# A change to a kernel

A Trainium2 kernel in Tile for eight cores. Each change is traced through the code before it is run; then its result is given, and at the end why.

## The inputs

From the reference program:

~~~python
D_MODEL = 1024
BATCH = 1
SEQ = 2048
DEPTH = 1
POOL_WIDTH = D_MODEL
POOL_GROUPS = 4
POOL_GROUP_WIDTH = POOL_WIDTH // POOL_GROUPS
POOL_WINDOWS = (2, 4, 8, 16)
GLA_HEADS = 4
GLA_KEY_WIDTH = D_MODEL // 2
GLA_VALUE_WIDTH = D_MODEL
GLA_HEAD_K = GLA_KEY_WIDTH // GLA_HEADS
GLA_HEAD_V = GLA_VALUE_WIDTH // GLA_HEADS
GLA_GATE_RANK = 16
GLA_GATE_NORMALIZER = 16.0
GLA_CHUNK = 64
N_BRANCHES = 2
RMS_EPS = 1e-6
IN_SPLITS = (POOL_WIDTH, POOL_WIDTH, GLA_KEY_WIDTH, GLA_KEY_WIDTH, GLA_VALUE_WIDTH, GLA_VALUE_WIDTH, GLA_GATE_RANK, GLA_GATE_RANK, D_MODEL, D_MODEL)
IN_WIDTH = sum(IN_SPLITS)
kernel_name = "hybrid_pool_gla_gated_block"
_drawn_inputs = setup_float32
def setup_float32(seed: int = 0) -> dict:
    key = jax.random.key(0)
    ks = jax.random.split(key, 20)
    def nrm(k, shape, scale):
        return jax.random.normal(k, shape, jnp.float32) * scale
    L = DEPTH
    return {
        "x": nrm(ks[0], (BATCH, SEQ, D_MODEL), 1.0),
        "c": nrm(ks[1], (BATCH, D_MODEL), 1.0),
        "w_ada": nrm(ks[2], (L, D_MODEL, 3 * D_MODEL), 0.5 * D_MODEL ** -0.5),
        "b_ada": nrm(ks[3], (L, 3 * D_MODEL), 0.02),
        "g_pre": 1.0 + nrm(ks[4], (L, D_MODEL), 0.02),
        "g_post": 1.0 + nrm(ks[5], (L, D_MODEL), 0.02),
        "w_in": nrm(ks[6], (L, D_MODEL, IN_WIDTH), D_MODEL ** -0.5),
        "pool_w": nrm(ks[7], (L, POOL_GROUPS, POOL_GROUP_WIDTH, POOL_GROUP_WIDTH), POOL_GROUP_WIDTH ** -0.5),
        "pool_scale": 1.0 + nrm(ks[8], (L, POOL_WIDTH), 0.02),
        "gk_up_fwd": nrm(ks[9], (L, GLA_GATE_RANK, GLA_KEY_WIDTH), GLA_GATE_RANK ** -0.5),
        "gk_bias_fwd": nrm(ks[10], (L, GLA_KEY_WIDTH), 0.02),
        "gk_up_bwd": nrm(ks[11], (L, GLA_GATE_RANK, GLA_KEY_WIDTH), GLA_GATE_RANK ** -0.5),
        "gk_bias_bwd": nrm(ks[12], (L, GLA_KEY_WIDTH), 0.02),
        "gla_norm_g": 1.0 + nrm(ks[13], (L, GLA_HEAD_V), 0.02),
        "w_proj_pool": nrm(ks[14], (L, POOL_WIDTH, D_MODEL), POOL_WIDTH ** -0.5),
        "w_proj_gla": nrm(ks[15], (L, GLA_VALUE_WIDTH, D_MODEL), GLA_VALUE_WIDTH ** -0.5),
        "w_out": nrm(ks[16], (L, D_MODEL, D_MODEL), D_MODEL ** -0.5),
    }
def setup_float32(seed=0):
    import zlib
    import numpy as np
    out = dict(_drawn_inputs(seed))
    spreads = {}
    factors = {'g_pre': 5.643,
     'g_post': 22.443,
     'pool_scale': 26.478,
     'gk_bias_fwd': 64.0,
     'gk_bias_bwd': 64.0,
     'gla_norm_g': 64.0}
    for name, (base, spread) in spreads.items():
        noise = np.random.default_rng([zlib.crc32(name.encode()), seed]).standard_normal(out[name].shape)
        drawn = base * np.exp(spread * noise) if base else spread * noise
        out[name] = jnp.asarray(drawn.astype(out[name].dtype))
    for name, factor in factors.items():
        out[name] = (out[name] * factor).astype(out[name].dtype)
    return out
def setup_inputs():
    return {k: jnp.asarray(v).astype(jnp.bfloat16) for k, v in setup_float32(0).items()}
~~~

## The kernel

This version passes the check below.

~~~python
import numpy as np
import concourse.bass as bass
from concourse import mybir
from concourse.libnrt import ArmIdentity
from concourse.kernels.custom_comms.operand import get_peer_info
F32 = mybir.dt.float32
BF = mybir.dt.bfloat16
U8 = mybir.dt.uint8
ALU = mybir.AluOpType
AF = mybir.ActivationFunctionType
ET = mybir.EngineType
GROUPS = [list(range(8))]
D = 1024
KT = 8
T = 256
WINDOWS = (2, 4, 8, 16)
O_PIN, O_PG, O_Q, O_K, O_V, O_GG, O_LF, O_LB, O_BP, O_BG = 0, 1024, 2048, 2560, 3072, 4096, 5120, 5136, 5152, 6176
PIECES = ((0, 0, 128), (1, 0, 64), (1, 64, 64))
GROUPED = (((1, 2, 4), (3, 5), (6, 7)), ((1,), (4, 5), (2, 6), (3, 7)), ((1,), (4, 5), (2, 6), (3, 7)))
SEM_OF = tuple({q: 4 * i + j for j, qs in enumerate(g) for q in qs} for i, g in enumerate(GROUPED))
LO, HI, ALL = slice(0, 512), slice(512, 1024), slice(0, 1024)
def sent_columns(i, q):
    return (LO, HI) if i == 2 and q in (2, 3, 6, 7) else (ALL,)
HT_ORDER = (0, 1, 6, 4, 2, 3, 7, 5)
SYNC = mybir.DependencyInfo(mybir.DependencyClass.Sync, mybir.DependencyReason.DATA)
def input_shard_spec():
    eight = ("core_a", "core_b", "hbm")
    return {"x": (None, eight, None), "c": (None, eight), "w_ada": (None, eight, None)}
def _edge_tables():
    tab = np.zeros((8, 4 * 16 + 16), dtype=np.float32)
    for r in range(8):
        for g, w in enumerate(WINDOWS):
            for e in range(16):
                pos = r * T + (e if e < 8 else T - 16 + e)
                cnt = min(pos + w // 2, 8 * T) - max(pos - w // 2, 0)
                tab[r, g * 16 + e] = w / cnt
        if r > 0:
            tab[r, 64 + r - 1] = 1.0
        if r < 7:
            tab[r, 72 + r + 1] = 1.0
    return tab
def kernel(tc, ins, outs):
    nc = tc.nc
    PE, ACT, DVE, POOL, SP = nc.tensor, nc.scalar, nc.vector, nc.gpsimd, nc.sync
    out = outs[0][0] if len(outs[0].shape) == 3 else outs[0][:, :]
    x = ins["x"][0]
    w_in = ins["w_in"][0].rearrange("(k p) n -> p k n", p=128)
    edge_dram = nc.inline_tensor(_edge_tables(), name="edge_tab")
    from contextlib import ExitStack
    es = ExitStack()
    with es:
        const = es.enter_context(tc.sbuf_pool(name="const", bufs=1))
        wpool = es.enter_context(tc.sbuf_pool(name="wpool", bufs=9))
        work = es.enter_context(tc.sbuf_pool(name="work", bufs=1))
        tmp = es.enter_context(tc.sbuf_pool(name="tmp", bufs=2))
        psum = es.enter_context(tc.psum_pool(name="psum", bufs=1))
        es.enter_context(tc.manual_schedule())
        def mm_ps(shape, dt=F32, name="mm"):
            return psum.tile(shape, dt, tag="mm", bufs=6, name=name)
        def aux_ps(shape, dt=F32, name="aux"):
            return psum.tile(shape, dt, tag="aux", bufs=2, name=name)
        ACT.preload_act_table_set("natural_log_exp_and_others")
        xt = const.tile([128, 2, D], BF, name="xt")
        SP.dma_start(out=xt[:, 0, :], in_=x[0:128, :])
        stage_c = const.tile([1, 128], BF, name="stage_c")
        SP.dma_start(out=stage_c[:], in_=ins["c"][:, :])
        SP.dma_start(out=xt[:, 1, :], in_=x[128:256, :])
        wada = work.tile([128, 3 * D], BF, tag="wada", name="wada")
        bada = const.tile([24, 128], BF, name="bada")
        def load_ada(c):
            return SP.dma_start(out=wada[:, c * D:(c + 1) * D], in_=ins["w_ada"][0][:, c * D:(c + 1) * D])
        load_ada(0)
        SP.dma_start(out=bada[:], in_=ins["b_ada"][0].rearrange("(j p) -> j p", p=128))
        load_ada(1)
        stage = const.tile([18, 128], BF, name="stage")
        SP.dma_start(out=stage[0:8, :], in_=ins["g_pre"][0].rearrange("(r f) -> r f", f=128))
        ones = const.tile([128, 128], BF, name="ones")
        DVE.memset(ones[:], 1.0)
        warm = const.tile([128, 512], BF, name="warm")
        DVE.memset(warm[:], 0.5)
        ident = const.tile([128, 128], BF, name="ident")
        POOL.affine_select(ident[:], ones[:], pattern=[[-1, 128]], compare_op=ALU.is_equal, fill=0.0, base=0, channel_multiplier=1)
        eighth = const.tile([24, 24], BF, name="eighth")
        DVE.tensor_scalar_mul(eighth[:], ident[0:24, 0:24], 0.125)
        epsc = const.tile([128, 1], F32, name="epsc")
        DVE.memset(epsc[:], 1e-6)
        ss = const.tile([128, 5], F32, name="ss")
        rstd = const.tile([128, 3], F32, name="rstd")
        pair = const.tile([128, 128], F32, name="pair")
        pair_b = const.tile([128, 128], BF, name="pair_b")
        mean_w = const.tile([128, 128], BF, name="mean_w")
        DVE.memset(mean_w[:], 1.0 / 256.0)
        wlr = const.tile([128, KT, 32], BF, name="wlr")
        lr = const.tile([128, 2, 128], BF, name="lr")
        DVE.memset(lr[:], 1.0)
        lrT = const.tile([128, T], BF, name="lrT")
        gup = const.tile([128, 256], BF, name="gup")
        SP.dma_start(out=wlr[:], in_=w_in[:, :, O_LF:O_LF + 32])
        def load(key, c0, t=None):
            t = wpool.tile([128, KT, 256], BF, tag="w", name=f"{key}{c0}") if t is None else t
            return t, SP.dma_start(out=t[:] , in_=ins[key][0].rearrange("(k p) n -> p k n", p=128)[:, :, c0:c0 + 256])
        def loads(key, c0, n):
            return [load(key, c0 + 256 * i)[0] for i in range(n)]
        wk = loads("w_in", O_K, 1)
        def gate_weights(d, what, n, row):
            for i in range(2):
                r0 = 64 * i + 32 * d + row
                SP.dma_start(out=gup[r0:r0 + n, :], in_=what[:, 256 * i:256 * i + 256])
        def gate_bias(d):
            gate_weights(d, ins[("gk_bias_fwd", "gk_bias_bwd")[d]], 1, 16)
        gate_weights(0, ins["gk_up_fwd"][0], 16, 0)
        gate_weights(1, ins["gk_up_bwd"][0], 16, 0)
        gate_bias(0)
        wps = mm_ps([128, 512], name="wps")
        def spin(n, cols=512):
            for _ in range(n):
                PE.matmul(wps[:, 0:cols], lhsT=ones[:], rhs=warm[:, 0:cols], start=True, stop=True)
        xT = [mm_ps([128, 4, 128], name=f"xT{j}") for j in range(4)]
        xn = work.tile([128, KT, T], BF, tag="asT", name="xn")
        diag = const.tile([128, 2, 128], BF, name="diag")
        junk = work.tile([128, 512], BF, name="junk")
        junk2 = work.tile([128, D], BF, tag="y1", name="junk2")
        bias = const.tile([128, 2], F32, name="bias")
        def x_squares(m):
            ACT.activation(junk[:, 0:512], xt[:, m, 0:512], AF.Square, accum_out=ss[:, 2 * m:2 * m + 1])
            DVE.scalar_tensor_tensor(junk2[:, 0:512], xt[:, m, 512:1024], 1.0, xt[:, m, 512:1024], op0=ALU.mult, op1=ALU.mult, accum_out=ss[:, 2 * m + 1:2 * m + 2])
            DVE.tensor_scalar(bias[:, m:m + 1], ss[:, 2 * m + 1:2 * m + 2], 1.0 / D, 1e-6, op0=ALU.mult, op1=ALU.add)
        def x_stats(m):
            ACT.activation(rstd[:, m:m + 1], ss[:, 2 * m:2 * m + 1], AF.Ln, scale=1.0 / D, bias=bias[:, m:m + 1])
            ACT.activation(rstd[:, m:m + 1], rstd[:, m:m + 1], AF.Exp, scale=-0.5)
        def x_transpose(m):
            for k in range(KT):
                PE.matmul(xT[2 * m + k // 4][:, k % 4, :], lhsT=xt[:, m, k * 128:(k + 1) * 128], rhs=diag[:, m, :], start=True, stop=True)
        def x_evac(m, engs):
            for half, eng in enumerate(engs):
                dst, src = xn[:, 4 * half:4 * half + 4, m * 128:(m + 1) * 128], xT[2 * m + half][:]
                if eng is ACT:
                    ACT.copy(dst, src)
                else:
                    DVE.tensor_copy(dst, src)
        ada = const.tile([128, 8, 16], F32, name="ada")
        seg = work.tile([128, 16, 65], F32, tag="p1", name="seg")
        g16 = [work.tile([128, 2, 16, 65], F32, tag=f"g16{d}", name=f"g16{d}") for d in range(2)]
        la = [g[:, 0] for g in g16]
        cum = [g[:, 1] for g in g16]
        tri_f = tmp.tile([128, 4, 128], BF, tag="tm1", bufs=5, name="tri_f")
        tri = const.tile([128, 4, 128], U8, name="tri")
        with tc.collective(replica_groups=GROUPS, shared_outs=[ada[:]], sems=1) as cc:
            POOL.memset(seg[:], 1.0)
            POOL.memset(seg[:, :, 0:1], 0.0)
            POOL.memset(la[0][:, :, 64:65], 0.0)
            POOL.memset(la[1][:, :, 0:1], 0.0)
            POOL.memset(tri_f[:], 1.0)
            POOL.affine_select(tri_f[:], tri_f[:], pattern=[[0, 4], [1, 128]], compare_op=ALU.is_ge, fill=0.0, base=0, channel_multiplier=-1)
            POOL.tensor_copy(tri[:], tri_f[:])
            for c in range(2):
                POOL.tensor_add(pair_b[:, 64 * c:64 * c + 64], ident[:, 0:64], ident[:, 64:128])
                POOL.tensor_copy(pair[:, 64 * c:64 * c + 64], ident[:, 0:64])
                POOL.tensor_add(pair[:, 64 * c:64 * c + 64], pair[:, 64 * c:64 * c + 64], ident[:, 64:128])
            spin(4)
            cps = aux_ps([128, 1], name="cps")
            PE.matmul(cps[:], lhsT=stage_c[:], rhs=ones[0:1, 0:1], start=True, stop=True)
            spin(4)
            x_squares(0)
            ce = const.tile([128, 1], F32, name="ce")
            ACT.activation(ce[:], cps[:], AF.Exp, scale=-1.0)
            x_stats(0)
            DVE.tensor_scalar_add(ce[:], ce[:], 1.0)
            DVE.reciprocal(ce[:], ce[:])
            sc = const.tile([128, 1], BF, name="sc")
            DVE.tensor_mul(sc[:], ce[:], cps[:])
            x_squares(1)
            x_stats(1)
            adaps = mm_ps([128, 16], name="adaps")
            def ada_columns(ps, j0, n):
                PE.matmul(ps[:], lhsT=bada[:], rhs=eighth[:, j0:j0 + n], start=True, stop=False)
                for j in range(n):
                    PE.matmul(ps[:, j:j + 1], lhsT=wada[:, (j0 + j) * 128:(j0 + j + 1) * 128], rhs=sc[:], start=False, stop=(j == n - 1))
            cols = const.tile([128, 18], F32, name="cols")
            for m in range(2):
                DVE.tensor_scalar_mul(diag[:, m, :], ident[:], rstd[:, m:m + 1])
            stps = aux_ps([128, 8], BF, name="stps")
            PE.transpose(stps[:], stage[0:8, :], ident[0:8, 0:8])
            DVE.tensor_copy(cols[:, 0:8], stps[:])
            ada_columns(adaps, 0, 16)
            x_transpose(0)
            x_transpose(1)
            ada_mine = const.tile([128, 16], F32, name="ada_mine")
            DVE.tensor_copy(ada_mine[:, 0:8], adaps[:, 0:8])
            ada_ready = DVE.scalar_tensor_tensor(ada_mine[:, 8:16], adaps[:, 8:16], 0.125, cols[:, 0:8], op0=ALU.add, op1=ALU.mult)
            (recv,) = cc.sems
            inc = cc.remote_dma_broadcast_einops(ada[:], ada_mine[:], remote_sem=recv, repeat="R p f -> S p R f")
            cc.wait_inc(recv, inc, acquire=[ada[:]])
        x_evac(0, (ACT, ACT))
        x_evac(1, (DVE, ACT))
        spin(3)
        ada_sum = const.tile([128, 16], F32, name="ada_sum")
        DVE.tensor_reduce(ada_sum[:], ada[:].rearrange("p r c -> p c r"), axis=mybir.AxisListType.X, op=ALU.add)
        shift, gs = ada_sum[:, 0:8], ada_sum[:, 8:16]
        hT = [const.tile([128, T], BF, name=f"hT{k}") for k in range(KT)]
        spin(2)
        for k in HT_ORDER:
            if k in (6, 7):
                ACT.activation(hT[k][:], xn[:, k, :], AF.Identity, bias=shift[:, k:k + 1], scale=gs[:, k:k + 1])
            else:
                eng = POOL if k in (4, 5) else DVE
                eng.tensor_scalar(hT[k][:], xn[:, k, :], gs[:, k:k + 1], shift[:, k:k + 1], op0=ALU.mult, op1=ALU.add)
        def own(k):
            return hT[k][:]
        def proj_pair(w, name):
            ps = mm_ps([128, 2, T], name=name)
            for i in range(2):
                for k in range(KT):
                    PE.matmul(ps[:, i, :], lhsT=w[:, k, i * 128:(i + 1) * 128], rhs=own(k), start=(k == 0), stop=(k == KT - 1))
            return ps
        t, dma = load("w_in", O_K + 256)
        tc.add_manual_dep(dma.ins, ada_ready.ins.name, SYNC, reason="the ada exchange goes first")
        wk.append(t)
        gate_bias(1)
        wpin = loads("w_in", O_PIN, 2)
        load_ada(2)
        wpin += loads("w_in", O_PIN + 512, 2)
        wv = loads("w_in", O_V, 4)
        edge = const.tile([128, 80], F32, name="edge")
        SP.dma_start(out=edge[:], in_=edge_dram[bass.ds(SP.partition_id(), 1), :].to_broadcast([128, 80]))
        SP.dma_start(out=stage[8:16, :], in_=ins["pool_scale"][0].rearrange("(r f) -> r f", f=128))
        SP.dma_start(out=stage[16:18, :], in_=ins["gla_norm_g"][0].rearrange("(r f) -> r f", f=128))
        wq = loads("w_in", O_Q, 2)
        ada_dram = nc.dram_tensor("gate_row", [1, D], F32)
        gg = const.tile([128, D], F32, name="gg")
        lrps = [aux_ps([128, 32], name=f"lrps{m}") for m in range(2)]
        kps0 = [mm_ps([128, T], name=f"kps0{i}") for i in range(2)]
        for k in HT_ORDER:
            first, last = k == HT_ORDER[0], k == HT_ORDER[-1]
            for m in range(2):
                PE.matmul(lrps[m][:], lhsT=hT[k][:, m * 128:(m + 1) * 128], rhs=wlr[:, k, :], start=first, stop=last)
            PE.matmul(kps0[0][:], lhsT=wk[0][:, k, 0:128], rhs=own(k), start=first, stop=last)
        for m in range(2):
            ACT.copy(lr[:, m, :].rearrange("p (i d c) -> p i d c", i=2, d=2)[:, :, :, 0:16],
                     lrps[m][:].rearrange("p (d c) -> p d c", d=2).unsqueeze(1).to_broadcast([128, 2, 2, 16]))
        kT = work.tile([128, 4, T], BF, tag="ke", bufs=1, name="kT")
        qT = work.tile([128, 4, T], BF, name="qT")
        def gate_logits():
            z = [[mm_ps([128, 2, T], name=f"z{d}{i}") for i in range(2)] for d in range(2)]
            for j in range(2):
                for d in range(2):
                    for i in range(2):
                        rows = slice(64 * i + 32 * d, 64 * i + 32 * d + 17)
                        PE.matmul(z[d][i][:, j, :], lhsT=gup[rows, j * 128:(j + 1) * 128], rhs=lrT[rows, :], start=True, stop=True)
            return [[t[:].rearrange("p a b -> p (a b)") for t in zd] for zd in z]
        az1 = work.tile([128, 2, 512], F32, tag="p12", name="az1")
        def log_decay(d, zs):
            azs = [tmp.tile([128, 512], F32, tag="az", name="az") if d == 0 else az1[:, i] for i in range(2)]
            for az, z in zip(azs, zs):
                ACT.activation(az[:], z, AF.Abs)
            for az in azs:
                ACT.activation(az[:], az[:], AF.Exp, scale=-1.0)
            for az in azs:
                ACT.activation(az[:], az[:], AF.Ln, bias=1.0)
            for i, (az, z) in enumerate(zip(azs, zs)):
                z3, az3 = z.rearrange("p (c t) -> p c t", t=64), az[:].rearrange("p (c t) -> p c t", t=64)
                DVE.scalar_tensor_tensor(la[d][:, 8 * i:8 * i + 8, d:d + 64], z3, 0.0, az3, op0=ALU.min, op1=ALU.subtract)
        Dc = const.tile([128, 2, 4, 4], F32, name="Dc")
        fA = const.tile([128, 2, 4, 2], F32, name="fA")
        fB = const.tile([128, 2, 4, 2], F32, name="fB")
        D12 = const.tile([128, 2, 4], F32, name="D12")
        tot = const.tile([128, 2, 4], F32, name="tot")
        ebig = [l[:, :, 0:64] for l in la]
        esml = [c[:, :, 0:64] for c in cum]
        def scan(d):
            DVE.tensor_tensor_scan(cum[d].rearrange("p a b -> p (a b)"), seg[:].rearrange("p a b -> p (a b)"),
                                   la[d].rearrange("p a b -> p (a b)"), 0.0, op0=ALU.mult, op1=ALU.add)
        def recentre(d):
            halves = cum[d].rearrange("p (g e) t -> p g e t", e=2)
            POOL.tensor_tensor(halves[:, :, 0, 0:64], halves[:, :, 0, 0:64], halves[:, :, 0, 64:65].to_broadcast([128, 8, 64]), op=ALU.subtract)
        def exps(d):
            ACT.activation(Dc[:, d].rearrange("p h c -> p (h c)"), cum[d][:, :, 64], AF.Exp, scale=1.0 / 16)
            ACT.activation(ebig[d], cum[d][:, :, 0:64], AF.Exp, scale=-1.0 / 16)
            ACT.activation(esml[d], cum[d][:, :, 0:64], AF.Exp, scale=1.0 / 16)
        def factors(d, eng):
            eng.tensor_mul(D12[:, d], Dc[:, d, :, 1], Dc[:, d, :, 2])
            eng.tensor_copy(fA[:, d, :, 1], Dc[:, d, :, 3])
            eng.tensor_mul(fA[:, d, :, 0], D12[:, d], Dc[:, d, :, 3])
            eng.tensor_copy(fB[:, d, :, 0], Dc[:, d, :, 0])
            eng.tensor_mul(fB[:, d, :, 1], D12[:, d], Dc[:, d, :, 0])
            eng.tensor_mul(tot[:, d], fB[:, d, :, 1], Dc[:, d, :, 3])
        def big(name):
            return work.tile([128, 4, T], BF, name=name)
        def c16(t):
            return t[:].rearrange("p h (c t) -> p (h c) t", c=4)
        def g8(t):
            return t[:].rearrange("p h (m t) -> p (h m) t", m=2)
        def core_scale(eng, dst, src, f):
            eng.tensor_tensor(g8(dst), g8(src), f.rearrange("p h m -> p (h m)").unsqueeze(2).to_broadcast([128, 8, 128]), op=ALU.mult)
        A = [big(f"A{d}") for d in range(2)]
        B = [big(f"B{d}") for d in range(2)]
        A256 = [big(f"A256{d}") for d in range(2)]
        B256 = [big(f"B256{d}") for d in range(2)]
        Ae = [work.tile([128, 4, 128], BF, name=f"Ae{d}") for d in range(2)]
        Bs = [work.tile([128, 4, 128], BF, name=f"Bs{d}") for d in range(2)]
        def project_k(ps, w, i):
            for k in range(KT):
                PE.matmul(ps, lhsT=w[:, k, i * 128:(i + 1) * 128], rhs=own(k), start=(k == 0), stop=(k == KT - 1))
        project_k(kps0[1][:], wk[0], 1)
        for i in range(2):
            DVE.tensor_copy(kT[:, i, :], kps0[i][:])
        lrtp = aux_ps([128, T], BF, name="lrtp")
        for m in range(2):
            PE.transpose(lrtp[:, m * 128:(m + 1) * 128], lr[:, m, :], ident[:])
        ACT.copy(lrT[:], lrtp[:])
        kps1 = mm_ps([128, 2, T], name="kps1")
        project_k(kps1[:, 0, :], wk[1], 0)
        zs = gate_logits()
        project_k(kps1[:, 1, :], wk[1], 1)
        DVE.tensor_copy(kT[:, 2:4, :], kps1[:])
        log_decay(0, zs[0])
        scan(0)
        recentre(0)
        log_decay(1, zs[1])
        scan(1)
        rec = const.tile([128, 8, 260], BF, name="rec")
        S = const.tile([128, 8, 256], BF, name="S")
        near = work.tile([128, 8, 136], F32, name="near")
        states = es.enter_context(ExitStack())
        cc = states.enter_context(tc.collective(replica_groups=GROUPS, shared_outs=[near[:], rec[:], S[:]], sems=3))
        U = work.tile([128, 8, T + 16], F32, name="U")
        for g in range(4):
            ps = proj_pair(wpin[g], f"pin{g}")
            ACT.copy(U[:, 2 * g:2 * g + 2, 8:8 + T], ps[:])
            if g == 2:
                exps(0)
                gps = aux_ps([128, 8], name="gps")
                ada_columns(gps, 16, 8)
        recentre(1)
        ends = const.tile([128, 136], F32, name="ends")
        ACT.copy(ends[:, 128:136], gps[:])
        for e, lo in ((0, 8), (1, T)):
            POOL.tensor_copy(ends[:, 64 * e:64 * e + 64].rearrange("p (c t) -> p c t", t=8), U[:, :, lo:lo + 8])
        inc = cc.remote_dma_broadcast_einops(near[:], ends[:], remote_sem=cc.sems[2], repeat="R p f -> S p R f")
        cc.wait_inc(cc.sems[2], inc, acquire=[near[:]])
        exps(1)
        def halo(eng, tag, side, lo):
            pick = tmp.tile([128, 8, 64], F32, tag=tag, bufs=1, name="pick")
            eng.tensor_tensor(pick[:], near[:, :, 64 - 64 * side:128 - 64 * side], edge[:, 64 + 8 * side:72 + 8 * side].unsqueeze(2).to_broadcast([128, 8, 64]), op=ALU.mult)
            eng.tensor_add(pick[:, 0:4], pick[:, 0:4], pick[:, 4:8])
            eng.tensor_add(pick[:, 0:2], pick[:, 0:2], pick[:, 2:4])
            p8 = pick[:].rearrange("p r (c t) -> p r c t", t=8)
            eng.tensor_add(U[:, :, lo:lo + 8], p8[:, 0], p8[:, 1])
        halo(POOL, "wsp", 0, 0)
        gate = const.tile([128, 4, 8], F32, name="gate")
        POOL.tensor_add(gate[:], near[:, 0:4, 128:136], near[:, 4:8, 128:136])
        POOL.tensor_add(gate[:, 0:2], gate[:, 0:2], gate[:, 2:4])
        POOL.tensor_add(gate[:, 0], gate[:, 0], gate[:, 1])
        POOL.dma_start(out=ada_dram[0].rearrange("(j p) -> p j", p=128), in_=gate[:, 0])
        factors(0, DVE)
        DVE.tensor_mul(c16(A[0]), c16(kT), ebig[0])
        core_scale(DVE, A256[0], A[0], fA[:, 0])
        factors(1, DVE)
        DVE.tensor_mul(c16(B[1]), c16(kT), esml[1])
        core_scale(DVE, B256[1], B[1], fB[:, 1])
        v = [const.tile([128, D], BF, name=f"v{m}") for m in range(2)]
        vps = {}
        def project_v(i, m, cs=(0, 1)):
            if 0 in cs:
                vps[i, m] = mm_ps([128, 512], name=f"vps{m}{i}")
            ps = vps[i, m]
            for c in cs:
                for k in range(KT):
                    PE.matmul(ps[:, c * 256:(c + 1) * 256], lhsT=hT[k][:, m * 128:(m + 1) * 128], rhs=wv[2 * i + c][:, k, :], start=(k == 0), stop=(k == KT - 1))
            if 1 in cs:
                ACT.copy(v[m][:, i * 512:(i + 1) * 512], ps[:])
        project_v(0, 0)
        project_v(0, 1)
        project_v(1, 0)
        stps = aux_ps([128, 18], BF, name="stps2")
        PE.transpose(stps[:], stage[:], ident[0:18, 0:18])
        DVE.tensor_copy(cols[:, 8:18], stps[:, 8:18])
        pay = const.tile([128, 8, 260], BF, name="pay")
        dec = pay[:, :, 256:260].rearrange("p (h x) e -> p h x e", x=2)
        st = const.tile([128, 8, 256], BF, name="st")
        POOL.memset(st[:, 0, 0:128], 0.0)
        POOL.memset(st[:, 7, 128:256], 0.0)
        def project_q(i):
            ps = proj_pair(wq[i], f"qps{i}")
            ACT.mul(qT[:, 2 * i:2 * i + 2, :], ps[:], 128.0 ** -0.5)
        def end_state(d):
            src = A256[0] if d == 0 else B256[1]
            tps = aux_ps([128, 8, 128], BF, name=f"ktps{d}")
            for h in range(4):
                for m in range(2):
                    PE.transpose(tps[:, h * 2 + m, :], src[:, h, m * 128:(m + 1) * 128], ident[:])
            ke = work.tile([128, 8, 128], BF, tag=("ke", "y0")[d], bufs=1, name=f"ke{d}")
            ACT.copy(ke[:], tps[:])
            return ke
        def end_kv(d, ke):
            for hp in range(2):
                ps = mm_ps([128, 2, 2, 128], name=f"kv{d}{hp}")
                for j in range(2):
                    h = hp * 2 + j
                    for m in range(2):
                        PE.matmul(ps[:, j].rearrange("p a b -> p (a b)"), lhsT=ke[:, h * 2 + m, :], rhs=v[m][:, h * 256:(h + 1) * 256], start=(m == 0), stop=(m == 1))
                DVE.tensor_copy(pay[:, hp * 4:hp * 4 + 4, d * 128:(d + 1) * 128], ps[:].rearrange("p a b c -> p (a b) c"))
        pooled = [const.tile([128, 2, T], BF, name=f"pooled{g}") for g in range(4)]
        def pool_group(g, eng):
            w, u = WINDOWS[g], U[:, 2 * g:2 * g + 2]
            n, step = T + 16, 1
            s = tmp.tile([128, 2, T + 16], F32, tag="wsp" if eng is POOL else "ws", bufs=1, name="ws")
            while step < w:
                n -= step
                src = u if step == 1 else s
                eng.tensor_add(s[:, :, 0:n], src[:, :, 0:n], src[:, :, step:step + n])
                step *= 2
            o = 8 - w // 2
            for e0, t0_ in ((0, 0), (8, T - 8)):
                eng.tensor_tensor(s[:, :, o + t0_:o + t0_ + 8], s[:, :, o + t0_:o + t0_ + 8],
                                  edge[:, g * 16 + e0:g * 16 + e0 + 8].unsqueeze(1).to_broadcast([128, 2, 8]), op=ALU.mult)
            def finish():
                DVE.scalar_tensor_tensor(pooled[g][:], s[:, :, o:o + T], 1.0 / w, u[:, :, 8:8 + T], op0=ALU.mult, op1=ALU.subtract)
            return finish
        for d in range(2):
            for xh_ in range(2):
                DVE.tensor_copy(dec[:, :, xh_, 2 * d], tot[:, d])
                DVE.tensor_sub(dec[:, :, xh_, 2 * d + 1], tot[:, d], dec[:, :, xh_, 2 * d])
        halo(DVE, "ws", 1, T + 8)
        ke0 = end_state(0)
        project_v(1, 1, (0,))
        ke1 = end_state(1)
        project_v(1, 1, (1,))
        pool_group(0, DVE)()
        end_kv(0, ke0)
        end_kv(1, ke1)
        inc = cc.remote_dma_broadcast_einops(rec[:], pay[:], remote_sem=cc.sems[0], rearrange="R P S F -> S P R F")
        cc.wait_inc(cc.sems[0], inc, acquire=[rec[:]])
        finish3 = pool_group(3, POOL)
        pool_group(1, DVE)()
        project_q(0)
        project_q(1)
        DVE.tensor_mul(c16(B[0]), c16(qT), esml[0])
        DVE.tensor_mul(c16(A[1]), c16(qT), ebig[1])
        pool_group(2, DVE)()
        finish3()
        wpg = loads("w_in", O_PG, 4)
        poolw = work.tile([128, 8, 256], BF, name="poolw")
        SP.dma_start(out=poolw[:], in_=ins["pool_w"][0].rearrange("g (k p) d -> p (g k) d", p=128))
        asT = work.tile([128, KT, T], BF, tag="asT", name="asT")
        def gated_pool(j):
            ps = proj_pair(wpg[j], f"pg{j}")
            spg = tmp.tile([128, 2, T], BF, tag="tm1", bufs=5, name="spg")
            ACT.activation(spg[:], ps[:], AF.Silu)
            return spg
        def gated_pool_out(j, spg):
            aps = mm_ps([128, 2, T], name=f"a{j}")
            for i in range(2):
                for k in range(2):
                    PE.matmul(aps[:, i, :], lhsT=poolw[:, j * 2 + k, i * 128:(i + 1) * 128], rhs=pooled[j][:, k, :], start=(k == 0), stop=(k == 1))
            for i in range(2):
                ct = j * 2 + i
                DVE.scalar_tensor_tensor(asT[:, ct, :], aps[:, i, :], cols[:, 8 + ct:9 + ct], spg[:, i, :], op0=ALU.mult, op1=ALU.mult)
        ACT.preload_act_table_set("silu_and_others")
        spg0 = gated_pool(0)
        spg1 = gated_pool(1)
        rdec = const.tile([128, 8, 2], F32, name="rdec")
        for d in range(2):
            DVE.tensor_add(rdec[:, :, d], rec[:, :, 256 + 2 * d], rec[:, :, 257 + 2 * d])
        curs = [None, None]
        for step in range(7):
            for d in range(2):
                a_, b_ = (step, step + 1) if d == 0 else (7 - step, 6 - step)
                nxt = work.tile([128, 128], F32, tag=f"S{d}", bufs=2, name=f"S{d}")
                kv = rec[:, a_, d * 128:(d + 1) * 128]
                if curs[d] is None:
                    DVE.tensor_copy(nxt[:], kv)
                else:
                    DVE.scalar_tensor_tensor(nxt[:], curs[d][:], rdec[:, a_, d:d + 1], kv, op0=ALU.mult, op1=ALU.add)
                POOL.tensor_copy(st[:, b_, d * 128:(d + 1) * 128], nxt[:])
                curs[d] = nxt
        inc = cc.remote_dma_broadcast_einops(S[:], st[:], remote_sem=cc.sems[1], rearrange="R P S F -> S P R F")
        cc.wait_inc(cc.sems[1], inc, acquire=[S[:]])
        core_scale(POOL, A256[1], A[1], fA[:, 1])
        core_scale(POOL, B256[0], B[0], fB[:, 0])
        def half_scale(eng, dst, src, lo, f):
            eng.tensor_tensor(dst[:], src[:, :, lo:lo + 128], f.unsqueeze(2).to_broadcast([128, 4, 128]), op=ALU.mult)
        for d in range(2):
            half_scale(POOL, Ae[d], A[d], 0, Dc[:, d, :, 1])
            half_scale(POOL, Bs[d], B[d], 128, Dc[:, d, :, 2])
        gated_pool_out(0, spg0)
        spg2 = gated_pool(2)
        gated_pool_out(1, spg1)
        spg3 = gated_pool(3)
        wgg = loads("w_in", O_GG, 4)
        wbp = loads("w_in", O_BP, 4)
        gpost = work.tile([128, D], BF, tag="ke", bufs=1, name="gpost")
        SP.dma_start(out=gpost[:], in_=ins["g_post"][:, :].to_broadcast([128, D]))
        SP.dma_start(out=gg[:], in_=ada_dram[:, :].to_broadcast([128, D]))
        wbg = loads("w_in", O_BG, 4)
        wpp = loads("w_proj_pool", 0, 4)
        wpgl = loads("w_proj_gla", 0, 4)
        wo = loads("w_out", 0, 1)
        spare = work.tile([128, 2, KT, 256], BF, tag="U", name="spare")
        for i, t in enumerate((work.tile([128, KT, 256], BF, tag="near", name="spare1"), spare[:, 0], spare[:, 1])):
            wo.append(load("w_out", 256 * (i + 1), t)[0])
        sg = const.tile([128, KT, T], BF, name="sg")
        tbp = work.tile([128, KT, T], BF, tag="wada", name="tbp")
        late = work.tile([128, 3, KT, T], BF, tag="p12", name="late")
        og, mg, tbg = late[:, 0], late[:, 1], late[:, 2]
        for j in range(4):
            ps = proj_pair(wgg[j], f"gg{j}")
            ACT.activation(sg[:, 2 * j:2 * j + 2, :], ps[:], AF.Silu)
            if j in (1, 2):
                gated_pool_out(1 + j, (spg2, spg3)[j - 1])
        for j in range(4):
            ps = proj_pair(wbp[j], f"bp{j}")
            ACT.activation(tbp[:, 2 * j:2 * j + 2, :], ps[:], AF.Tanh, scale=0.5)
        scT = [work.tile([128, 4, T], BF, tag=f"scT{m}", name=f"scT{m}") for m in range(2)]
        t0, t1 = slice(0, 128), slice(128, 256)
        for m, ts in enumerate((t0, t1)):
            fps = mm_ps([128, 4, 128], name=f"f{m}")
            bps = mm_ps([128, 4, 128], name=f"b{m}")
            for h in range(4):
                PE.matmul(bps[:, h, :], lhsT=B[1][:, h, ts], rhs=A[1][:, h, ts], start=True, stop=True)
            for h in range(4):
                PE.matmul(fps[:, h, :], lhsT=A[0][:, h, ts], rhs=B[0][:, h, ts], start=True, stop=True)
            ACT.copy(scT[m][:, :, ts], bps[:])
            DVE.copy_predicated(scT[m][:, :, ts], tri[:], fps[:])
        for m, ts, lh, rh in ((0, t1, Ae[0], Bs[0]), (1, t0, Bs[1], Ae[1])):
            ops_ = mm_ps([128, 4, 128], name=f"off{m}")
            for h in range(4):
                PE.matmul(ops_[:, h, :], lhsT=lh[:, h, :], rhs=rh[:, h, :], start=True, stop=True)
            ACT.copy(scT[m][:, :, ts], ops_[:])
        for j in range(4):
            ps = proj_pair(wbg[j], f"bg{j}")
            ACT.activation(tbg[:, 2 * j:2 * j + 2, :], ps[:], AF.Tanh, scale=0.5)
        POOL.tensor_scalar_mul(gpost[:], gpost[:], 0.5)
        POOL.tensor_mul(gg[:], gg[:], gpost[:])
        x2 = work.tile([64, 2, 512], BF, tag="A0", name="x2")
        gg2 = work.tile([128, 512], F32, tag="A1", name="gg2")
        for g, cs in enumerate((LO, HI)):
            rows = slice(64 * g, 64 * g + 64)
            POOL.tensor_copy(gg2[rows, :], gg[rows, cs])
            POOL.tensor_copy(x2[:, g, :], xt[rows, 1, LO])
        states.close()
        ev = [work.tile([128, 7, D], BF, tag=f"g16{m}", name=f"ev{m}") for m in range(2)]
        cc = es.enter_context(tc.collective(replica_groups=GROUPS, shared_outs=[e[:] for e in ev], sems=12))
        ACT.preload_act_table_set("natural_log_exp_and_others")
        ops_h, sqs = [None] * 4, [None] * 4
        def o_head(h):
            ps = mm_ps([128, 2, T], name=f"o{h}")
            for i in range(2):
                r = 2 * h + i
                for m in range(2):
                    PE.matmul(ps[:, i, :], lhsT=v[m][:, r * 128:(r + 1) * 128], rhs=scT[m][:, h, :], start=(m == 0), stop=False)
                PE.matmul(ps[:, i, :], lhsT=S[:, r, 0:128], rhs=B256[0][:, h, :], start=False, stop=False)
                PE.matmul(ps[:, i, :], lhsT=S[:, r, 128:256], rhs=A256[1][:, h, :], start=False, stop=True)
            sq = tmp.tile([128, 2, T], BF, tag="tm1", bufs=5, name="sq")
            ACT.activation(sq[:], ps[:], AF.Square)
            DVE.tensor_add(sq[:, 0, :], sq[:, 0, :], sq[:, 1, :])
            ops_h[h], sqs[h] = ps, sq
        def o_norm(h):
            ms = aux_ps([128, T], name=f"ms{h}")
            PE.matmul(ms[:], lhsT=mean_w[:], rhs=sqs[h][:, 0, :], start=True, stop=True)
            rs = tmp.tile([128, T], F32, tag="rs", name="rs")
            ACT.activation(rs[:], ms[:], AF.Ln, bias=epsc[:])
            ACT.activation(rs[:], rs[:], AF.Exp, scale=-0.5)
            t = tmp.tile([128, 2, T], BF, tag="tm1", bufs=5, name="og_t")
            for i in range(2):
                DVE.scalar_tensor_tensor(t[:, i, :], ops_h[h][:, i, :], cols[:, 16 + i:17 + i], rs[:], op0=ALU.mult, op1=ALU.mult)
            DVE.tensor_mul(og[:, 2 * h:2 * h + 2, :], t[:], sg[:, 2 * h:2 * h + 2, :])
        yp = work.tile([128, KT, T], BF, tag="p1", name="yp")
        def y_pool(j, t0_, n):
            ts = slice(t0_, t0_ + n)
            yps = mm_ps([128, 2, n], name=f"ypp{t0_}{j}")
            for i in range(2):
                for k in range(KT):
                    PE.matmul(yps[:, i, :], lhsT=wpp[j][:, k, i * 128:(i + 1) * 128], rhs=asT[:, k, ts], start=(k == 0), stop=(k == KT - 1))
            DVE.scalar_tensor_tensor(yp[:, 2 * j:2 * j + 2, ts], tbp[:, 2 * j:2 * j + 2, ts], 1.0, yps[:], op0=ALU.add, op1=ALU.mult)
        o_head(0)
        o_head(1)
        o_head(2)
        o_norm(0)
        o_head(3)
        o_norm(1)
        y_pool(0, 0, 128)
        o_norm(2)
        y_pool(1, 0, 128)
        o_norm(3)
        y_pool(2, 0, 128)
        y_pool(3, 0, 128)
        def y_gla(m, p0, n, half):
            ts, cs = slice(m * 128 + p0, m * 128 + p0 + n), slice(4 * half, 4 * half + 4)
            yps = mm_ps([128, 4, n], name=f"ygp{m}{p0}{half}")
            for i in range(4):
                w = wpgl[2 * half + i // 2]
                for k in range(KT):
                    PE.matmul(yps[:, i, :], lhsT=w[:, k, (i % 2) * 128:(i % 2 + 1) * 128], rhs=og[:, k, ts], start=(k == 0), stop=(k == KT - 1))
            def merge():
                t = tmp.tile([128, 4, n], BF, tag="tm1", bufs=5, name="yg_t")
                DVE.scalar_tensor_tensor(t[:], tbg[:, cs, ts], 1.0, yps[:], op0=ALU.add, op1=ALU.mult)
                DVE.tensor_add(mg[:, cs, ts], t[:], yp[:, cs, ts])
            return merge
        y = [work.tile([128, D], BF, tag=f"y{m}", name=f"y{m}") for m in range(2)]
        def out_tile(m):
            ssq = tmp.tile([128, 4], F32, tag="ssq", name="ssq")
            yt = work.tile([128, D], BF, tag="B0", name="yt")
            pss = [mm_ps([128, 256], name=f"out{m}{c}") for c in range(4)]
            for ks in ((0, 1, 2, 3), (4, 5, 6, 7)):
                for c in range(4):
                    for k in ks:
                        PE.matmul(pss[c][:], lhsT=mg[:, k, m * 128:(m + 1) * 128], rhs=wo[c][:, k, :], start=(k == 0), stop=(k == KT - 1))
            r = tmp.tile([128, 1], F32, tag="r", name="r")
            rb = tmp.tile([128, 1], F32, tag="rb", name="rb")
            last = aux_ps([128, 2], name=f"last{m}")
            for c in range(4):
                ACT.activation(junk[:, 0:256], pss[c][:], AF.Square, scale=0.5, accum_out=ssq[:, c:c + 1] if c < 3 else last[:, 0:1])
                if c == 3:
                    ACT.activation(last[:, 1:2], last[:, 0:1], AF.Ln, scale=1.0 / D, bias=rb[:])
                    ACT.activation(r[:], last[:, 1:2], AF.Exp, scale=-0.5)
                if c == 2:
                    DVE.tensor_reduce(rb[:], ssq[:, 0:3], axis=mybir.AxisListType.X, op=ALU.add)
                    DVE.tensor_scalar(rb[:], rb[:], 1.0 / D, 1e-6, op0=ALU.mult, op1=ALU.add)
                DVE.tensor_mul(yt[:, c * 256:(c + 1) * 256], pss[c][:], gg[:, c * 256:(c + 1) * 256])
            def finish():
                ACT.mul(yt[:, HI], yt[:, HI], r[:])
                DVE.scalar_tensor_tensor(y[0][:, LO], yt[:, LO], r[:], xt[:, 0, LO], op0=ALU.mult, op1=ALU.add)
                DVE.tensor_add(y[0][:, HI], yt[:, HI], xt[:, 0, HI])
            return finish
        def out_half(p0, before=lambda: None, last=False):
            ts = slice(128 + p0, 192 + p0)
            chunks = (slice(0, 256), slice(256, 384), slice(384, 512)) if last else (slice(0, 256), slice(256, 512))
            pss = [mm_ps([128, cs.stop - cs.start], name=f"out{p0}{c}") for c, cs in enumerate(chunks)]
            for ks in ((0, 1, 2, 3), (4, 5, 6, 7)):
                for c, cs in enumerate(chunks):
                    ws = slice(cs.start % 256, cs.start % 256 + cs.stop - cs.start)
                    for k in ks:
                        for g in range(2):
                            PE.matmul(pss[c][64 * g:64 * g + 64, :], lhsT=mg[:, k, ts], rhs=wo[2 * g + cs.start // 256][:, k, ws], start=(k == 0), stop=(k == KT - 1))
            before()
            sq2 = tmp.tile([128, 3], F32, tag="ssq", name="sq2")
            for c, cs in enumerate(chunks):
                ACT.activation(junk[:, 0:cs.stop - cs.start], pss[c][:], AF.Square, scale=0.5, accum_out=sq2[:, c:c + 1])
                DVE.tensor_mul(yts[:, p0 // 64, cs], pss[c][:], gg2[:, cs])
            parts = [(pair, sq2[:, c:c + 1]) for c in range(len(chunks))]
            if not last:
                hi = tmp.tile([128, 2], BF, tag="sqh", name="sqh")
                lo = tmp.tile([128, 2], BF, tag="sql", name="sql")
                DVE.tensor_copy(hi[:], sq2[:, 0:2])
                DVE.tensor_sub(lo[:], sq2[:, 0:2], hi[:])
                parts = [(pair_b, t[:, c:c + 1]) for c in range(2) for t in (hi, lo)]
            r = tmp.tile([128, 1], F32, tag="r", name="r")
            def row_sums():
                total = aux_ps([128, 1], name=f"sum{p0}")
                for i, (w, sq) in enumerate(parts):
                    for rows in (slice(0, 64), slice(64, 128)) if last else (slice(0, 128),):
                        PE.matmul(total[rows, :], lhsT=w[:, rows], rhs=sq, start=(i == 0), stop=(i == len(parts) - 1))
                ACT.activation(r[:], total[:], AF.Ln, scale=1.0 / D, bias=epsc[:])
                ACT.activation(r[:], r[:], AF.Exp, scale=-0.5)
            def finish(between=lambda: None):
                rows, low, high = slice(p0, p0 + 64), slice(0, 64), slice(64, 128)
                ACT.mul(y[1][rows, HI], yts[high, p0 // 64, :], r[high, :])
                DVE.scalar_tensor_tensor(y[1][rows, LO], yts[low, p0 // 64, :], r[low, :], x2[:, p0 // 64, :], op0=ALU.mult, op1=ALU.add)
                between()
                DVE.tensor_add(y[1][rows, HI], y[1][rows, HI], xt[rows, 1, HI])
            return row_sums, finish
        for j in range(3):
            y_pool(j, 128, 64)
        y_gla(0, 0, 128, 0)()
        y_gla(0, 0, 128, 1)()
        finish = out_tile(0)
        yts = work.tile([128, 2, 512], BF, tag="B1", name="yts")
        finish()
        y_pool(3, 128, 64)
        y_gla(1, 0, 64, 0)()
        y_gla(1, 0, 64, 1)()
        for j in range(2):
            y_pool(j, 192, 64)
        row_sums, finish = out_half(0)
        for j in range(2, 4):
            y_pool(j, 192, 64)
        row_sums()
        finish(y_gla(1, 64, 64, 0))
        y_gla(1, 64, 64, 1)()
        row_sums, finish = out_half(64, last=True)
        row_sums()
        finish()
        by_logical = {}
        for kk in range(128):
            a = ArmIdentity(kk, n=128)
            by_logical[a.logical] = a
        outv = out.rearrange("(r m p) d -> m p r d", r=8, m=2)
        for arm in tc.SwitchCoreId(engines=[ET.Pool, ET.SP], n=128):
            rank = arm.logical % 8
            first = arm.logical - rank
            if rank == 0:
                cc.wait_entry_barrier(synchronizes=[])
                def engines_of(q):
                    return get_peer_info(by_logical[first + q].pa, arm.pa).peer_dma_mask.bit_count()
                for i, (m, p0, n) in enumerate(PIECES):
                    ps_ = slice(p0, p0 + n)
                    (POOL if m else SP).dma_start(out=outv[m, ps_, 0, :], in_=y[m][ps_, :])
                    for qs in GROUPED[i]:
                        cc.wait_inc(cc.sems[SEM_OF[i][qs[0]]], sum(engines_of(q) * len(sent_columns(i, q)) for q in qs), acquire=[ev[m][ps_, q - 1, :] for q in qs])
                        for run in ((1,), (2, 4)) if qs == (1, 2, 4) else (qs,):
                            d = run[1] - run[0] if len(run) > 1 else 1
                            rows, slots = slice(run[0], run[-1] + 1, d), slice(run[0] - 1, run[-1], d)
                            SP.dma_start(out=outv[m, ps_, rows, :], in_=ev[m][ps_, slots, :])
            else:
                to = get_peer_info(arm.pa, by_logical[first].pa)
                for i, (m, p0, n) in enumerate(PIECES):
                    ps_ = slice(p0, p0 + n)
                    for cs in sent_columns(i, rank):
                        cc.remote_dma(ev[m][ps_, rank - 1, cs], y[m][ps_, cs], remote_sem=cc.sems[SEM_OF[i][rank]], pid=to.peer_pid,
                                      routing_id=to.peer_routing_id, dma_engine_mask=to.peer_dma_mask)
~~~

## The check

Each version is built for the chip and then run in the instruction-level simulator with its race detector on. The run must end, and the outputs must be finite and agree with the reference within bounds. A version can fail by a data race, a semaphore race, a deadlock, NaN or inf, wrong values, a read of memory that it has not written, or a refusal by the build. The simulator fills memory that was never written with NaN and refuses most reads of bytes that still belong to an earlier tile. Tile gives a tile its slot at its first write; tiles of one tag take their slots in the order in which the code first writes them, while other ready work may be reordered; a deadlock over slots is found when the kernel is built. The race detector takes semaphore waits and drains, with what follows from them, as order. Queue order serves between TensorE's matmuls and transposes, except in the row-tile case below; on another engine it does not order a compute instruction's write after an earlier compute instruction's read, whatever the distance. It also counts as data races, when nothing orders them, two engines on one PSUM bank and 32-partition quadrant, reads included; two matmuls from different row tiles of one tiling mode into one bank and quadrant; and two Pool instructions in which different Q7 cores both read or both write the same 16 partitions, the cores being counted from each operand's start partition. A wait on an engine's compute instruction covers its earlier compute instructions. Most reads of SBUF or PSUM bytes last written under another tensor's name are refused, padding included.

## Change 1, to the kernel above

~~~diff
--- before.py
+++ after.py
@@ -177,17 +177,19 @@
                 for j in range(n):
                     PE.matmul(ps[:, j:j + 1], lhsT=wada[:, (j0 + j) * 128:(j0 + j + 1) * 128], rhs=sc[:], start=False, stop=(j == n - 1))
             cols = const.tile([128, 18], F32, name="cols")
-            for m in range(2):
+            def x_diag(m):
                 DVE.tensor_scalar_mul(diag[:, m, :], ident[:], rstd[:, m:m + 1])
+            ada_columns(adaps, 0, 16)
             stps = aux_ps([128, 8], BF, name="stps")
             PE.transpose(stps[:], stage[0:8, :], ident[0:8, 0:8])
+            x_diag(0)
+            x_transpose(0)
             DVE.tensor_copy(cols[:, 0:8], stps[:])
-            ada_columns(adaps, 0, 16)
-            x_transpose(0)
-            x_transpose(1)
             ada_mine = const.tile([128, 16], F32, name="ada_mine")
             DVE.tensor_copy(ada_mine[:, 0:8], adaps[:, 0:8])
             ada_ready = DVE.scalar_tensor_tensor(ada_mine[:, 8:16], adaps[:, 8:16], 0.125, cols[:, 0:8], op0=ALU.add, op1=ALU.mult)
+            x_diag(1)
+            x_transpose(1)
             (recv,) = cc.sems
             inc = cc.remote_dma_broadcast_einops(ada[:], ada_mine[:], remote_sem=recv, repeat="R p f -> S p R f")
             cc.wait_inc(recv, inc, acquire=[ada[:]])
~~~

### Trace

1. The single hunk, in diff order.
- `for m in range(2):` becomes `def x_diag(m):`. It writes `diag[:, m, :]` from `ident` and `rstd[:, m:m + 1]`.
- `ada_columns(adaps, 0, 16)` moves ahead of the `stps` transpose (mm bank `adaps`).
- `x_diag(0)` and `x_transpose(0)` follow that transpose (banks `xT0`, `xT1`).
- `DVE.tensor_copy(cols[:, 0:8], stps[:])` now comes after them.
- `x_diag(1)` and `x_transpose(1)` (banks `xT2`, `xT3`) move behind `ada_ready`, still before the broadcast. No shape, tag or index changes.

2. Names. `adaps = mm_ps([128, 16], ...)`, `ada_columns` and `cols` are bound above the first call. `x_diag` is bound before both calls. Does anything use the `m` the removed loop left behind? `x_evac` and `x_transpose` take it as a parameter, and later uses such as `lrps` bind their own `m`. Closed.

3. Slots of tag `mm`, 6 buffers. First writes before: `wps` (`spin(4)`), `adaps`, `xT0`, `xT1`, `xT2`, `xT3`. After: `wps`, `adaps`, then `xT0`, `xT1` from `x_transpose(0)`, and `xT2`, `xT3` from `x_transpose(1)`. The order is identical and six tiles fit six slots, so no write waits for a release. Tag `aux`, 2 buffers: `cps`, then `stps`; `lrps0` comes third, much later. It waits for the last `cps` reader, `DVE.tensor_mul(sc[:], ce[:], cps[:])`, already written above. Together 8 banks of 2 KiB.

4. Can the queues wait in a cycle?
- PE: `ada_columns` (needs `sc`, `wada`, `bada`, `eighth`), `stps` transpose, 8 matmuls with `diag[:, 0, :]`, 8 with `diag[:, 1, :]`.
- DVE: `sc`, `bias` for m=1, `x_diag(0)`, `cols`, the two `ada_mine` writes, `x_diag(1)`.

`x_diag(0)` needs only `rstd[:, 0:1]` from ACT. `cols` needs the transpose, which needs `ada_columns`, which needs `sc`, earlier on DVE. `ada_ready` needs `adaps` and `cols`. `x_diag(1)` needs `rstd[:, 1:2]`, whose `x_stats(1)` waits only on `x_squares(1)`. The last 8 matmuls need `x_diag(1)`. If tracking were coarse on `diag`, `x_diag(1)` would also wait for the first 8 matmuls, whose inputs all lie earlier. Every edge points backward; no cycle.

5. Reads of values before they are written. k=0, 3 and 7 of `x_transpose(0)` read `xt[:, 0, ...]` (loaded by the first DMA) and `diag[:, 0, :]` (just written). k=0 to 7 of `x_transpose(1)` read `diag[:, 1, :]` after `x_diag(1)`. `xT[2 * m + k // 4]` gives 0 and 1 for m=0, 2 and 3 for m=1, and all four quarters of each bank are filled. `x_evac` follows outside the collective. `ada_columns` with j0=0, n=16 reads `wada` columns 0 to 2047, exactly `load_ada(0)` and `load_ada(1)`.

6. PSUM conflicts. DVE may read `adaps` or `stps` while PE fills `xT0`/`xT1`: does any bank coincide? Tiles are padded to a bank each and all eight are live separately, so no. The trailing PE matmuls no longer precede `ada_mine`, but none of them writes `adaps`. Its last writer is j=15, before the transpose.

7. Accumulation bits. In `adaps` the first matmul has `start=True`, and the 16 others have `start=False` on one column each. The Trainium skill's PSUM page says `first_mm` clears the bank's bits over the written quadrants. Nothing else starts in that bank within the group: the K=8 transpose, now behind it, targets `stps`. All 128 rows are written by the K=24 starter, so the 16 columns overwrite then add. In the `xT` banks each matmul is its own start/stop, so clearing bits for a neighbouring quarter loses nothing.

8. Vector operands. The Trainium skill's VectorE page warns that queue order does not make a same-engine read-after-write safe. The pairs are `cols` to `ada_ready` (now with the `ada_mine[:, 0:8]` copy between) and none for `x_diag`. Tile tracks the RAW edge and emits the wait. `ada_ready` has one PSUM tensor, `adaps`; `cols` is SBUF, both from partition 0.

9. Exchange. The broadcast reads `ada_mine`, written by the copy and `ada_ready`; both precede it in code. `inc`, `recv` and the acquire are unchanged. `tc.add_manual_dep(dma.ins, ada_ready.ins.name, ...)` still names the same instruction, written before that load. A wait there cannot depend on `x_transpose(1)`.

10. Weighing. No new write meets an older reader, no slot order moves, and the arithmetic is the same. The riskiest new access is `x_diag(1)` writing `diag` while PE reads its other half; the disjoint index `diag[:, m, :]` closes it. The forecast is a pass.

Verdict before the run: it passes the check (chance of passing: 96 in 100).

### Result

The version passed the check.

## Why change 1 passed

A near version read memory that it had not written, or went out of bounds:

~~~text
concourse.bass_interp.WorkerFailure: Worker process crashed during simulation: 1 (exit code 1), 2 (exit code 1), 3 (exit code 1), 4 (exit code 1), 5 (exit code 1), 6 (exit code 1), 7 (exit code 1), 8 (exit code 1)
Worker 1 raised RuntimeError: Attempt to read data for sbuf tensor diag_160 (id: 27) accessed memory that's uninitialized
(The other workers' errors are in this exception's `raised`, and on stderr.)
~~~

From that version to this one:

~~~diff
--- before.py
+++ after.py
@@ -185,5 +185,4 @@
             x_diag(0)
             x_transpose(0)
-            x_transpose(1)
             DVE.tensor_copy(cols[:, 0:8], stps[:])
             ada_mine = const.tile([128, 16], F32, name="ada_mine")
@@ -191,4 +190,5 @@
             ada_ready = DVE.scalar_tensor_tensor(ada_mine[:, 8:16], adaps[:, 8:16], 0.125, cols[:, 0:8], op0=ALU.add, op1=ALU.mult)
             x_diag(1)
+            x_transpose(1)
             (recv,) = cc.sems
             inc = cc.remote_dma_broadcast_einops(ada[:], ada_mine[:], remote_sem=recv, repeat="R p f -> S p R f")
~~~

The edit splits one loop that wrote both halves of `diag` into `x_diag(0)` and `x_diag(1)`, so each `x_transpose(m)` is right only if its own `x_diag(m)` stands earlier in the code. Tile takes a read's dependency from writes already traced; a later write is no producer for it.

In this version `x_diag(1)` is written directly before `x_transpose(1)`, whose matmuls take `rhs=diag[:, m, :]` with m = 1. The line `DVE.tensor_scalar_mul(diag[:, m, :], ident[:], rstd[:, m:m + 1])` has therefore filled the second half, and the read waits for it.

The near version had `x_transpose(1)` right after `x_transpose(0)`, with `x_diag(1)` only after `ada_ready`. The eight matmuls then read `diag[:, 1, :]` with nothing written there. The message names that tensor: `diag_160` "accessed memory that's uninitialized". It does not name the instruction, but in the printed code only the matmuls of `x_transpose` read `diag`, and the half for m = 0 had been written; that leaves the m = 1 matmuls, whose call is the only line that differs.

The remaining moves keep their order too: `ada_columns` still follows `sc`, the copy into `cols` still precedes `ada_ready`, and the mm tiles are still first written as `wps`, `adaps`, `xT0` to `xT3`.

On a chip. No chip run of this version is shown, and a pass in the simulator leaves that open.

The trace in hindsight. The forecast was right. Step 5 decided it: "`diag[:, 1, :]` after `x_diag(1)`" is the order that the near version lacked. Step 3's slot order recounts correctly: six `mm` tiles for six buffers, two `aux` tiles before `lrps`.

Step 5 names only k=0, 3 and 7 of `x_transpose(0)`; that is true but a sample, since all eight k read `diag[:, 0, :]`. In step 8 the word "now" is wrong: the `ada_mine[:, 0:8]` copy stood between the copy into `cols` and `ada_ready` before the edit too.

The result settles the doubts of steps 4 and 6 for the simulator: no deadlock and no PSUM race was reported. Step 10 put the risk in `x_diag(1)` writing beside PE reads of the other half; the near run shows the sharper risk was the write standing after its reader, which step 5 had closed.

To carry over. When a loop that fills a buffer is split and its parts are moved among their readers, check for each index that the writing call stands before the reading call in the code, since Tile orders a read only after writes traced before it.
